# A change to a kernel

A Trainium2 kernel in raw Bass. Each change is traced through the code before it is run; then its result is given, and at the end why.

## The inputs

From the reference program:

~~~python
D_MODEL = 2048
BATCH = 1
SEQ = 256
DEPTH = 1
N_MEM = 256
WIDTH_A = D_MODEL
WIDTH_B = D_MODEL
MIX_WIDTH = WIDTH_A + WIDTH_B
HEAD_DIM = 128
N_HEADS_B = WIDTH_B // HEAD_DIM
CONV_WIDTH_A = 3
CONV_WIDTH_B = 4
LRU_C = 8.0
XATTN_HEADS = 4
XATTN_HEAD_DIM = D_MODEL // XATTN_HEADS
IN_COLS = 4 * WIDTH_A + 2 * WIDTH_B
RMS_EPS = 1e-6
kernel_name = "hymba_shortconv_rglru_memxattn"
_drawn_inputs = setup_inputs
def setup_inputs(seed: int = 0) -> dict:
    key = jax.random.key(seed)
    ks = jax.random.split(key, 24)
    f32 = jnp.float32
    nrm = lambda k, shape, scale: jax.random.normal(k, shape, f32) * scale
    a_base = jax.random.uniform(ks[10], (DEPTH, WIDTH_B), f32, 0.9, 0.999)
    return {
        "x": nrm(ks[0], (BATCH, SEQ, D_MODEL), 1.0),
        "mem": nrm(ks[1], (BATCH, N_MEM, D_MODEL), 1.0),
        "norm_mix_g": 1.0 + nrm(ks[2], (DEPTH, D_MODEL), 0.02),
        "w_in": nrm(ks[3], (DEPTH, D_MODEL, IN_COLS), D_MODEL ** -0.5),
        "conv_a_w": nrm(ks[4], (DEPTH, CONV_WIDTH_A, WIDTH_A), CONV_WIDTH_A ** -0.5),
        "conv_a_b": nrm(ks[5], (DEPTH, WIDTH_A), 0.01),
        "conv_b_w": nrm(ks[6], (DEPTH, CONV_WIDTH_B, WIDTH_B), CONV_WIDTH_B ** -0.5),
        "conv_b_b": nrm(ks[7], (DEPTH, WIDTH_B), 0.01),
        "w_rgate": nrm(ks[8], (DEPTH, N_HEADS_B, HEAD_DIM, HEAD_DIM), HEAD_DIM ** -0.5),
        "b_rgate": nrm(ks[9], (DEPTH, WIDTH_B), 0.01),
        "w_igate": nrm(ks[11], (DEPTH, N_HEADS_B, HEAD_DIM, HEAD_DIM), HEAD_DIM ** -0.5),
        "b_igate": nrm(ks[12], (DEPTH, WIDTH_B), 0.01),
        "lru_lambda": jnp.log(a_base) - jnp.log1p(-a_base),
        "w_out": nrm(ks[13], (DEPTH, MIX_WIDTH, D_MODEL), MIX_WIDTH ** -0.5),
        "norm_x_g": 1.0 + nrm(ks[14], (DEPTH, D_MODEL), 0.02),
        "norm_mem_g": 1.0 + nrm(ks[15], (DEPTH, D_MODEL), 0.02),
        "w_q": nrm(ks[16], (DEPTH, D_MODEL, D_MODEL), D_MODEL ** -0.5),
        "w_kv": nrm(ks[17], (DEPTH, D_MODEL, 2 * D_MODEL), D_MODEL ** -0.5),
        "w_o": nrm(ks[18], (DEPTH, D_MODEL, D_MODEL), D_MODEL ** -0.5),
        "norm_f_g": 1.0 + nrm(ks[19], (D_MODEL,), 0.02),
    }
def setup_inputs(seed=0):
    import zlib
    import numpy as np
    out = dict(_drawn_inputs(seed))
    spreads = {}
    factors = {'norm_mix_g': 3.364,
     'conv_a_b': 43.589,
     'conv_b_b': 57.664,
     'b_rgate': 64.0,
     'b_igate': 64.0,
     'norm_x_g': 28.575,
     'norm_mem_g': 27.149,
     'norm_f_g': 8.526}
    for name, (base, spread) in spreads.items():
        noise = np.random.default_rng([zlib.crc32(name.encode()), seed]).standard_normal(out[name].shape)
        drawn = base * np.exp(spread * noise) if base else spread * noise
        out[name] = __import__('jax').numpy.asarray(drawn.astype(out[name].dtype))
    for name, factor in factors.items():
        out[name] = (out[name] * factor).astype(out[name].dtype)
    return out
~~~

## The kernel

This version passes the check below. Parts that the changes do not touch are left out, as marked.

~~~python
from contextlib import ExitStack
import numpy as np
import concourse.bass as bass
from concourse import mybir
from concourse.alu_op_type import AluOpType as ALU
F32 = mybir.dt.float32
F32R = mybir.dt.float32r
ACT = mybir.ActivationFunctionType
AX_X = mybir.AxisListType.X
P = 128
EPS = 1e-6
LRU_C = 8.0
HEADS = 4
def hybrid_layer(nc, x, mem, norm_mix_g, w_in, conv_a_w, conv_a_b, conv_b_w, conv_b_b,
                 w_rgate, b_rgate, w_igate, b_igate, lru_lambda, w_out,
                 norm_x_g, norm_mem_g, w_q, w_kv, w_o, norm_f_g, out):
    S, D = x.shape[1], x.shape[2]
    M = mem.shape[1]
    assert x.shape[0] == 1 and M == S and S == 2 * P
    TT = S // P
    KD = D // P
    KM = w_out.shape[1] // P
    UW = 1024
    PW = 256
    PK = UW // PW
    PU = KD // PK
    MW = 512
    MK = UW // MW
    MT = PW // P
# ... lines 30 to 33 left out
    PAIRS = D // PW
    NG = D // MW
# ... lines 36 to 38 left out
    U_GO = KM // MK
# ... lines 40 to 48 left out
    xs = x[0].rearrange("(t p) d -> p t d", p=P)
# ... lines 50 to 53 left out
    with ExitStack() as ctx:
        def sb(name, shape, dt=F32, stack=ctx):
            return stack.enter_context(nc.sbuf_tensor(name, shape, dt))
        def sem(name):
            return ctx.enter_context(nc.semaphore(name))
        raw = sb("raw", [P, RING, UW])
        w_hi = sb("w_hi", [P, RING, UW], F32R)
        w_lo = sb("w_lo", [P, RING, UW], F32R)
        xT = sb("xT", [P, KD, 2, S], F32R)
        yT = sb("yT", [P, KM, 2, S], F32R)
        h = sb("h", [P, TT, D])
        memb = sb("memb", [P, TT, D])
# ... lines 66 to 73 stand in the diff
        VN = {n: KD * k for k, n in enumerate(
            ["mix_g", "x_g", "mem_g", "aw0", "aw1", "aw2", "ab", "bw0", "bw1", "bw2", "bw3", "bb", "br", "bi", "lam"])}
# ... lines 76 to 83 stand in the diff
                                  small[:, 38:40], small[:, 40:42])
        s_max, s_nmax, s_sum, s_rsum = small[:, 42:44], small[:, 44:46], small[:, 46:48], small[:, 48:50]
        acc = ctx.enter_context(nc.psum_tensor("acc", [P, 2, 2, 512], F32))
        aux = ctx.enter_context(nc.psum_tensor("aux", [P, 4, 512], F32))
        raw_landed = [sem(f"raw_landed{s}") for s in range(RING)]
        raw_freed = sem("raw_freed")
        wait_carrier = sem("wait_carrier")
        hi_ready = sem("hi_ready")
        units_used = sem("units_used")
# ... lines 93 to 100 stand in the diff
        half_ready = sem("half_ready")
        gate_w_landed, gates_done = sem("gate_w_landed"), sem("gates_done")
        conv_b_step, gb_sig = sem("conv_b_step"), sem("gb_sig")
        gate_sig, tanh_ready = sem("gate_sig"), sem("tanh_ready")
        d1_ready, d_ready, s_ready, q_ready, a_ready = (sem("one_plus_t"), sem("d_ready"), sem("s_ready"),
                                                       sem("q_ready"), sem("a_ready"))
        mult_ready, mult_first, ixc_ready, u_ready = sem("mult_ready"), sem("mult_first"), sem("ixc_ready"), sem("u_ready")
# ... lines 108 to 114 stand in the diff
        pv_done, o_hi, o_lo = sem("pv_done"), sem("o_hi"), sem("o_lo")
        fg_landed, o_squared, f_stat = sem("fg_landed"), sem("o_squared"), sem("f_stat")
        f_ready, stored = sem("f_ready"), sem("stored")
        with ExitStack() as first:
            xn = sb("xn", [P, TT, D], stack=first)
            sp = sb("sp", [P, 8, KD], stack=first)
            junk = sb("junk", [P, 2, D // 2], stack=first)
        with ExitStack() as mixer:
# ... lines 123 to 125 left out
            xb = tile("xb", 3)
            cv = tile("cv", 2)
            xc, g_pre, g_sig = tile("xc"), tile("g_pre"), tile("g_sig")
            t2, ig, dd, ss, qq, aa, va = (tile(n) for n in ("t2", "ig", "dd", "ss", "qq", "aa", "va"))
            gw = sb("gw", [P, 2, MT, P], stack=mixer)
# ... lines 131 to 138 stand in the diff
        qT = sb("qT", [P, HC, S], stack=attention)
        vv = sb("vv", [P, TT, HD], stack=attention)
        pp = sb("pp", [P, TT, M], stack=attention)
        pT = sb("pT", [P, TT, S], stack=attention)
        fg = sb("fg", [P, D], stack=attention)
# ... lines 144 to 153 stand in the diff
                    first_column = sp_.snap(first_column)
                sp_.wait_ge(raw_freed, i * per + c + 1)
                if not isinstance(base, int) and k0 == col == 0:
                    sp_.sem_inc(wait_carrier, 1)
                dst = raw[:, c % RING, :].rearrange("p (k n) -> p k n", k=nk)
                src = w[:, k0:k0 + nk, bass.ds(first_column, width)]
                sp_.dma_start(dst, src).then_inc(raw_landed[c % RING], 16)
# ... lines 161 to 182 left out
            for n in range(NG):
                values(0, 0, U_WO + n * U_V, 0, n * MW, wo_r)
            for k in range(2 * TT):
                t, c = k // 2, k % 2
                sp_.wait_ge(f_ready, k + 1)
                cols = slice(c * (D // 2), (c + 1) * (D // 2))
                sp_.dma_start(outs[:, t, cols], h[:, t, cols]).then_inc(stored, 16)
# ... lines 190 to 214 stand in the diff
                pool.wait_ge(gates_done, i)
                gate_weights(i * MT)
            pool.wait_ge(turn_lo, 3 * KD)
            pool.dma_start(fg[:], norm_f_g.rearrange("(o d) -> o d", o=1).to_broadcast([P, D])).then_inc(fg_landed, 16)
        @block.tensor
        def _(pe):
            def project_unit(i, per, c, src, a, q):
                s = c % RING
                pe.wait_ge(raw_freed, i * per + c + 1 + RING)
                for kk in range(PK):
                    kc = q * PK + kk
                    for m in range(MT):
# ... lines 227 to 229 left out
                        high = (acc[:, a, m, 0:S], wl, src[:, kc, 0, :])
# ... lines 231 to 247 left out
            def turn(src, c):
                for t in range(TT):
                    mm = nc.tensor.transpose(aux[:, c % 4, t * P:(t + 1) * P], src[:, t, c * P:(c + 1) * P], ident[:])
                mm.then_inc(turn_done, 1)
            pe.wait_ge(ident_ready, 1)
            pe.wait_ge(vrows_landed, 16 * 11)
            for k in range(2):
# ... lines 255 to 274 stand in the diff
                                for m in range(MT):
# ... lines 276 to 288 stand in the diff
                            if q == 4:
                                pe.wait_ge(mem_staged, i * 4 + 2 * s + 2)
                            pe.wait_ge(turn_lo, i * 8 + KD + 4 * s + (q - 4) - 3)
                            for t in range(TT):
                                mm = nc.tensor.transpose(aux[:, q - 4, t * P:(t + 1) * P],
                                                         stage[:, t, (q - 4) * P:(q - 3) * P], ident[:])
                            mm.then_inc(turn_done, 1)
            G0 += NG
            pe.wait_ge(turn_lo, 2 * KD)
            for g in range(2):
# ... lines 299 to 305 stand in the diff
                        turn(h, c)
            G0 += 2
            def scores(groups):
                pe.wait_ge(acc_freed, groups + 4)
                for t in range(TT):
# ... lines 311 to 321 left out
            def weigh_values(i, groups):
                pe.wait_ge(pt_ready, i + 1)
                pe.wait_ge(acc_freed, groups + 5)
                for d in range(HC):
                    for mk in range(TT):
                        mm = nc.tensor.matmul(aux[:, 2 + d // 2, (d % 2) * S:(d % 2 + 1) * S],
# ... lines 328 to 335 stand in the diff
                for q in range(U_V):
                    mix_unit(i, per, u + U_KH + q, xT, 0, q, KD)
                    if q == 1:
                        scores(groups)
                    if q == 5:
                        turn_p(head)
            pe.wait_ge(turn_lo, 3 * KD)
            with pe.Fori(0, HEADS - 1) as i:
                queries_values(i, U_HEAD, U_ATT, i * 5 + G0, i)
                for g in range(2):
                    a = 1 - g
                    pe.wait_ge(acc_freed, i * 5 + G0 + 3 + g + 1)
# ... lines 348 to 353 stand in the diff
            for n in range(NG):
                pe.wait_ge(acc_freed, G0 + n + 1)
                for q in range(U_V):
                    if n == 0:
                        pe.wait_ge(o_lo, 2 * ((q * MK) // HC + 1))
# ... lines 359 to 362 left out
        def _(act):
            def high(i, per, c):
                s = c % RING
                act.wait_ge(raw_landed[s], i * (per // RING * 16) + (c // RING + 1) * 16)
# ... lines 367 to 389 stand in the diff
            nc.scalar.activation(sp[:, 1, :], sp[:, 0, :], ACT.Exp, scale=-1.0).then_inc(softplus_act, 1)
# ... lines 391 to 404 stand in the diff
                                                 bias=v_("br", i * MT + m)).then_inc(gate_sig, 1)
# ... lines 406 to 421 stand in the diff
                        act.wait_ge(acc_freed, i * len(KINDS) + 8)
                        nc.scalar.activation(g_sig[:], g_pre[:], ACT.Sigmoid).then_inc(ga_sig, 1)
# ... lines 424 to 433 stand in the diff
                    for q in range(U_GO):
                        c = U_OUT + s * U_GO + q
                        high(i, 2 * U_GO, c + RING)
                        if 5 <= q < 9:
                            k = q - 5
                            turned_high(xT[:, bass.ds(i * 8 + 4 * s + k, 1), 0, :].rearrange("p a b -> p (a b)"),
                                        v_("mem_g", i * 8 + 4 * s + k), i * 8 + KD + 4 * s + k + 1, k)
# ... lines 441 to 453 stand in the diff
                    nc.scalar.activation(h_rt, h_rs, ACT.Sqrt).then_inc(h_stat, 1)
                if c % PU == PU - 1:
                    copy_half(half_k, c // PU, HALVES + NG + 2 + c // PU)
            def softmax(i):
                act.wait_ge(score_max, i * 2 + 2)
                for t in range(TT):
                    nc.scalar.activation(pp[:, t, :], aux[:, 0, t * M:(t + 1) * M], ACT.Exp, bias=s_nmax[:, t:t + 1],
                                         scale=h_sc[:, t:t + 1], accum_out=s_sum[:, t:t + 1]).then_inc(exp_done, 1)
            def queries_values(i, per, u, groups, head):
                for c in range(U_KH + U_V):
# ... lines 464 to 468 left out
                    if c == U_KH + 6:
                        act.wait_ge(p_turned, head + 1)
                        nc.scalar.activation(pT[:].rearrange("p a b -> p (a b)"), aux[:, 1, :], ACT.Copy).then_inc(pt_ready, 1)
                    if c == U_KH + U_V - 1:
                        nc.scalar.activation(vv[:, 0, :], acc[:, 0, 0, :], ACT.Copy).then_inc(v_act, 1)
            def heads_out(head):
                act.wait_ge(pv_done, head + 1)
                for b in range(2):
                    o = oT[:, bass.ds(head * HC + 2 * b, 2), 0, :] if not isinstance(head, int) else \
                        oT[:, head * HC + 2 * b:head * HC + 2 * b + 2, 0, :]
                    nc.scalar.activation(o, aux[:, 2 + b, :].rearrange("p (a b) -> p a b", a=2), ACT.Copy).then_inc(o_hi, 1)
            G0 = HALVES + NG + 2
# ... lines 481 to 490 left out
            for n in range(NG):
                for q in range(U_V):
# ... lines 493 to 497 left out
                    if q == U_V - 1:
                        act.wait_ge(acc_freed, G0 + 3 + n + 3)
                        for t in range(TT):
                            if n + t:
                                act.wait_ge(o_squared, n * 2 + t)
                            nc.scalar.activation(pp[:].rearrange("p a b -> p (a b)"), h[:, t, n * MW:(n + 1) * MW], ACT.Square,
                                                 accum_out=f_ss[:, t, n:n + 1]).then_inc(o_squared, 1)
            act.wait_ge(f_stat, 2)
            nc.scalar.activation(f_rt, f_rs, ACT.Sqrt).then_inc(f_stat, 1)
        @block.vector
        def _(dve):
            v = nc.vector
            def low(i, per, c):
                s = c % RING
                dve.wait_ge(hi_ready, i * per + c + 1)
# ... lines 513 to 560 stand in the diff
            def add_half(dst, a, halves, half_tile, ready=None):
                dve.wait_ge(half_ready, halves)
                v.tensor_tensor(dst, acc[:, a, :, 0:S], half_tile[:], ALU.add).then_inc(acc_freed, 1)
            NK = len(KINDS)
            with dve.Fori(0, PAIRS) as i:
                def freed(g):
                    dve.wait_ge(acc_freed, i * NK + g + 3)
                for c in range(U_PAIR):
                    low(i, U_PAIR, c + RING)
                    if c == 3:
# ... lines 571 to 592 stand in the diff
                        v.scalar_tensor_tensor(out=qq[:], in0=ss[:], scalar=1.0, in1=ss[:], op0=ALU.subtract,
                                               op1=ALU.mult).then_inc(q_ready, 1)
                        v.tensor_scalar(aa[:], ss[:], -2.0, 1.0, ALU.mult, ALU.add).then_inc(a_ready, 1)
# ... lines 596 to 602 stand in the diff
                        dve.wait_ge(ixc_ready, i + 1)
                        v.tensor_tensor(ig[:], ig[:], qq[:], ALU.mult).then_inc(u_ready, 1)
                        dve.wait_ge(u_ready, i + 1)
                        dve.wait_ge(a_ready, i + 1)
# ... lines 607 to 619 stand in the diff
                    if c == 15:
# ... lines 621 to 636 stand in the diff
                        dve.wait_ge(conv_a_step, i * 6 + 6)
                        v.tensor_tensor(conv_a[:], conv_a[:], ba[:], ALU.mult).then_inc(ba_conv, 1)
                    if c == 23:
                        dve.wait_ge(half_ready, i * NK + 6)
                        v.tensor_tensor(g_pre[:], acc[:, 1, :, 0:S], half[:], ALU.add).then_inc(acc_freed, 1)
                        freed(5)
                        dve.wait_ge(ba_conv, i + 1)
                        v.tensor_tensor(va[:], conv_a[:], g_pre[:], ALU.mult).then_inc(ga_silu, 1)
                        dve.wait_ge(ga_silu, i + 1)
                        dve.wait_ge(ga_sig, i + 1)
                        v.tensor_tensor(va[:], va[:], g_sig[:], ALU.mult).then_inc(ya_ready, 1)
                        ky = bass.ds(i * MT, MT)
# ... lines 649 to 663 stand in the diff
                    for q in range(U_GO):
                        c = U_OUT + s * U_GO + q
                        low(i, 2 * U_GO, c + RING)
                        if q == 2:
                            dve.wait_ge(turn_done, i * 8 + KD + 4 * s)
                            for t in range(TT):
                                v.tensor_scalar(stage[:, t, :], memb[:, t, cols], m_rs[:, t:t + 1], None,
                                                ALU.mult).then_inc(mem_staged, 1)
# ... lines 672 to 677 left out
                        if q == U_GO - 1:
                            dve.wait_ge(units_used, i * (2 * U_GO) + c + 1)
                            v.tensor_tensor(h[:, :, cols], acc[:, s], h[:, :, cols], ALU.add).then_inc(acc_freed, 1)
            G0 += NG
            def stat(total, parts, mean, count_sem, first, wait):
                v.tensor_reduce(total, parts, AX_X, ALU.add).then_inc(count_sem, 1)
                dve.wait_ge(count_sem, first + 1)
# ... lines 685 to 691 stand in the diff
                    stat(h_s1, h_ss, h_rs, h_stat, 0, None)
                if c == 3:
                    dve.wait_ge(h_stat, 3)
                    v.reciprocal(h_rs, h_rt).then_inc(h_stat, 1)
                    dve.wait_ge(h_stat, 4)
                    v.tensor_scalar(h_sc, h_rs, SCORE_SCALE, None, ALU.mult).then_inc(h_stat, 1)
# ... lines 698 to 703 left out
            def queries_values(i, per, u, groups, halves, head):
                for c in range(U_KH + U_V):
# ... lines 706 to 709 left out
                    if c == U_KH + 2:
# ... lines 711 to 714 left out
                        v.scalar_tensor_tensor(out=s_nmax, in0=s_max, scalar=-1.0, in1=h_sc, op0=ALU.mult,
                                               op1=ALU.mult).then_inc(score_max, 1)
                    if c == U_KH + 3:
                        dve.wait_ge(exp_done, head * 2 + 2)
                        v.reciprocal(s_rsum, s_sum).then_inc(exp_scale, 1)
                        dve.wait_ge(exp_scale, head * 3 + 1)
                        for t in range(TT):
                            v.tensor_scalar(pp[:, t, :], pp[:, t, :], s_rsum[:, t:t + 1], None, ALU.mult).then_inc(exp_scale, 1)
                    if c == U_KH + U_V - 1:
                        dve.wait_ge(v_act, head + 1)
                        v.tensor_copy(vv[:, 1, :], acc[:, 0, 1, :]).then_inc(acc_freed, 1)
# ... lines 726 to 742 left out
            for n in range(NG):
                for q in range(U_V):
# ... lines 745 to 749 left out
                    if q == U_V - 1:
                        dve.wait_ge(units_used, u + 1)
                        cols = slice(n * MW, (n + 1) * MW)
                        v.tensor_tensor(h[:, :, cols], acc[:, (n + 1) % 2], h[:, :, cols], ALU.add).then_inc(acc_freed, 1)
# ... lines 754 to 756 left out
            v.reciprocal(f_rs, f_rt).then_inc(f_stat, 1)
            dve.wait_ge(f_stat, 4)
            dve.wait_ge(fg_landed, 16)
            for t in range(TT):
                for c in range(2):
                    cols = slice(c * (D // 2), (c + 1) * (D // 2))
                    v.scalar_tensor_tensor(out=h[:, t, cols], in0=h[:, t, cols], scalar=f_rs[:, t:t + 1], in1=fg[:, cols],
                                           op0=ALU.mult, op1=ALU.mult).then_inc(f_ready, 1)
_INS = ['x', 'mem', 'norm_mix_g', 'w_in', 'conv_a_w', 'conv_a_b', 'conv_b_w', 'conv_b_b', 'w_rgate', 'b_rgate',
        'w_igate', 'b_igate', 'lru_lambda', 'w_out', 'norm_x_g', 'norm_mem_g', 'w_q', 'w_kv', 'w_o', 'norm_f_g']
def kernel(**inputs):
# ... lines 768 to 775 left out
    shape = np.shape(inputs["x"])
# ... lines 777 to 780 left out
~~~

## The check

Each version is built for the chip and then run in the instruction-level simulator with its race detector on. The run must end, and the outputs must be finite and agree with the reference within bounds. A version can fail by a data race, a semaphore race, a deadlock, NaN or inf, wrong values, a read of memory that it has not written, or a refusal by the build. The simulator fills memory that was never written with NaN and refuses most reads of bytes that still belong to an earlier tile.

## Change 1, to the kernel above

~~~diff
--- before.py
+++ after.py
@@ -66,8 +66,11 @@
         ident = sb("ident", [P, P])
         vrows = sb("vrows", [P, 2, P])
         vec = sb("vec", [P, 2, P])
-        small = sb("small", [P, 64])
+        small = sb("small", [P, 54 + 2 * PAIRS])
         start = sb("start", [P, 2])
+        TURNS_BEFORE = (range(0, 8), range(8, 12), range(12, 16), ())
+        UNITS_AMID = (7, 11, 15)
+        h_chunks = lambda c: range(min(3 * c, KD), min(3 * c + 3, KD))
         hT = yT[:, 0:KD]
         oT = yT[:, KD:2 * KD]
         vflat = vec[:, :, :].rearrange("p a b -> p (a b)")
@@ -76,8 +79,10 @@
         VN["decay"] = VN["lam"] + KD
         def v_(name, m):
             return vflat[:, VN[name] + m:VN[name] + m + 1] if isinstance(m, int) else vflat[:, bass.ds(m + VN[name], 1)]
-        x_ss, x_rt, x_rs = small[:, 0:2], small[:, 2:4], small[:, 4:6]
-        m_ss, m_rt, m_rs = small[:, 6:8], small[:, 8:10], small[:, 10:12]
+        x_ss, x_ms = small[:, 50:54].rearrange("p (t n) -> p t n", t=2), small[:, 0:2]
+        x_rt, x_rs = small[:, 2:4], small[:, 4:6]
+        m_ss, m_s1 = small[:, 54:54 + 2 * PAIRS].rearrange("p (t n) -> p t n", t=2), small[:, 6:8]
+        m_rt, m_rs = small[:, 8:10], small[:, 10:12]
         h_ss, h_s1, h_rt, h_rs, h_sc = (small[:, 12:20].rearrange("p (t n) -> p t n", t=2), small[:, 20:22],
                                         small[:, 22:24], small[:, 24:26], small[:, 26:28])
         f_ss, f_s1, f_rt, f_rs = (small[:, 28:36].rearrange("p (t n) -> p t n", t=2), small[:, 36:38],
@@ -93,8 +98,9 @@
         acc_freed = sem("acc_freed")
         ident_zero, ident_ready = sem("ident_zero"), sem("ident_ready")
         vrows_landed, vec_turned, vec_ready = sem("vrows_landed"), sem("vec_turned"), sem("vec_ready")
-        softplus_act, softplus_step, softplus_dve = sem("softplus_act"), sem("softplus_step"), sem("softplus_dve")
-        x_landed = [sem(f"x_landed{t}") for t in range(TT)]
+        softplus_act, softplus_pool, softplus_dve = sem("softplus_act"), sem("softplus_pool"), sem("softplus_dve")
+        decay_ready = sem("decay_ready")
+        x_landed = [[sem(f"x_landed{t}{c}") for c in range(2)] for t in range(TT)]
         x_stat, x_scaled = sem("x_stat"), sem("x_scaled")
         turn_done, turn_hi, turn_lo = sem("turn_done"), sem("turn_hi"), sem("turn_lo")
         pads_zero = sem("pads_zero")
@@ -108,7 +114,8 @@
         scanned, gb_silu, yb_ready, yb_hi, yb_lo = sem("scanned"), sem("gb_silu"), sem("yb_ready"), sem("yb_hi"), sem("yb_lo")
         cv_ready, conv_a_step, ba_conv, ga_sig = sem("cv_ready"), sem("conv_a_step"), sem("ba_conv"), sem("ga_sig")
         ga_silu, ya_ready, ya_hi, ya_lo = sem("ga_silu"), sem("ya_ready"), sem("ya_hi"), sem("ya_lo")
-        mem_landed, mem_stat, mem_staged = sem("mem_landed"), sem("mem_stat"), sem("mem_staged")
+        mem_landed, mem_squared, mem_stat, mem_staged = (sem("mem_landed"), sem("mem_squared"), sem("mem_stat"),
+                                                         sem("mem_staged"))
         h_squared, h_stat = sem("h_squared"), sem("h_stat")
         scores_done, score_max, exp_done, exp_scale = sem("scores_done"), sem("score_max"), sem("exp_done"), sem("exp_scale")
         p_turned, pt_ready, v_act = sem("p_turned"), sem("pt_ready"), sem("v_act")
@@ -131,8 +138,7 @@
             ba, ca, conv_a = t2, dd, ss
         with ExitStack() as later:
             stage = sb("stage", [P, TT, MW], stack=later)
-            junk_a = sb("junk_a", [P, D], stack=later)
-            junk_v = sb("junk_v", [P, D], stack=later)
+            junk_a = sb("junk_a", [P, MW], stack=later)
         attention = ctx
         half_k = sb("half_k", [P, MT, S], stack=attention)
         kT = sb("kT", [P, HC, M], stack=attention)
@@ -144,10 +150,10 @@
         block = ctx.enter_context(nc.Block())
         @block.sync
         def _(sp_):
-            for t in range(TT):
-                for c in range(2):
+            for c in range(2):
+                for t in range(TT):
                     sp_.dma_start(h[:, t, c * (D // 2):(c + 1) * (D // 2)],
-                                  xs[:, t, c * (D // 2):(c + 1) * (D // 2)]).then_inc(x_landed[t], 16)
+                                  xs[:, t, c * (D // 2):(c + 1) * (D // 2)]).then_inc(x_landed[t][c], 16)
             def unit(i, per, c, w, k0, nk, base, col, width):
                 first_column = base + col
                 if not isinstance(base, int):
@@ -190,25 +196,36 @@
             sp_.wait_ge(stored, 16 * 2 * TT)
         @block.gpsimd
         def _(pool):
-            at = 0
-            for src in (norm_mix_g, norm_x_g, norm_mem_g, conv_a_w[0], conv_a_b, conv_b_w[0], conv_b_b,
-                        b_rgate, b_igate, lru_lambda):
-                r = src.rearrange("k (m c) -> (k m) c", c=P)
-                n = r.shape[0]
-                done = 0
-                while done < n:
-                    k = min(n - done, P - at % P)
-                    pool.dma_start(vrows[at % P:at % P + k, at // P, :], r[done:done + k, :]).then_inc(vrows_landed, 16)
-                    at, done = at + k, done + k
             pool.memset(ident[:], 0.0).then_inc(ident_zero, 1)
             pool.wait_ge(ident_zero, 1)
             pool.affine_select(out=ident[:], in_=ident[:], compare_op=ALU.not_equal, fill=1.0, base=0,
                                pattern=[[-1, P]], channel_multiplier=1).then_inc(ident_ready, 1)
+            def chain(ins):
+                steps[0] += 1
+                ins.then_inc(softplus_pool, 1)
+                pool.wait_ge(softplus_pool, steps[0])
             def gate_weights(head):
                 heads = slice(head, head + MT) if isinstance(head, int) else bass.ds(head, MT)
                 for k, w in enumerate((w_rgate, w_igate)):
                     pool.dma_start(gw[:, k], w[0, heads].rearrange("m i j -> i m j")).then_inc(gate_w_landed, 16)
             gate_weights(0)
+            z, den, inv, r, r2, poly, neg = (sp[:, k, :] for k in range(1, 8))
+            lam = vflat[:, VN["lam"]:VN["lam"] + KD]
+            steps = [0]
+            pool.wait_ge(softplus_act, 2)
+            chain(nc.gpsimd.tensor_scalar(den, z, 1.0, 2.0, ALU.mult, ALU.add))
+            pool.wait_ge(softplus_dve, 1)
+            chain(nc.gpsimd.tensor_tensor(r, z, inv, ALU.mult))
+            chain(nc.gpsimd.tensor_tensor(r2, r, r, ALU.mult))
+            chain(nc.gpsimd.tensor_scalar(poly, r2, 1.0 / 19, 1.0 / 17, ALU.mult, ALU.add))
+            for k in range(15, 0, -2):
+                chain(nc.gpsimd.tensor_tensor(poly, poly, r2, ALU.mult))
+                chain(nc.gpsimd.tensor_scalar(poly, poly, 1.0, 1.0 / k, ALU.mult, ALU.add))
+            chain(nc.gpsimd.tensor_tensor(poly, poly, r, ALU.mult))
+            chain(nc.gpsimd.tensor_scalar(neg, lam, -1.0, 0.0, ALU.mult, ALU.max))
+            chain(nc.gpsimd.tensor_scalar(neg, neg, LRU_C / 2, 0.0, ALU.mult, ALU.add))
+            chain(nc.gpsimd.tensor_scalar(poly, poly, LRU_C, 0.0, ALU.mult, ALU.add))
+            nc.gpsimd.tensor_tensor(vflat[:, VN["decay"]:VN["decay"] + KD], poly, neg, ALU.add).then_inc(decay_ready, 1)
             pool.wait_ge(units_used, PU)
             pool.dma_start(memb[:], ms).then_inc(mem_landed, 16)
             with pool.Fori(1, PAIRS) as i:
@@ -255,20 +272,23 @@
                 rows_k = P if k == 0 else (15 * KD - P)
                 mm = nc.tensor.transpose(aux[:, 0, k * P:k * P + rows_k], vrows[0:rows_k, k, :], ident[0:rows_k, 0:rows_k])
             mm.then_inc(vec_turned, 1)
-            pe.wait_ge(vec_ready, 1)
-            pe.wait_ge(x_scaled, 2)
-            for c in range(KD):
-                if c >= 4:
-                    pe.wait_ge(turn_lo, c - 3)
-                turn(xn, c)
-            pe.wait_ge(turn_lo, KD)
-            with pe.Fori(0, PAIRS) as i:
+            def pair(i, first):
                 for g in range(len(KINDS)):
                     pe.wait_ge(acc_freed, i * len(KINDS) + g + 1)
                     for q in range(PU):
                         c = g * PU + q
+                        if first and c == 0:
+                            pe.wait_ge(vec_ready, 1)
+                        for k in (TURNS_BEFORE[c] if first and c < PU else ()):
+                            if k % 4 == 0:
+                                pe.wait_ge(x_scaled, 2 * (k // 4 + 1))
+                            if k >= 4:
+                                pe.wait_ge(turn_lo, k - 3)
+                            turn(xn, k)
+                        if first and c < PU:
+                            pe.wait_ge(turn_lo, (c + 1) * PK)
                         project_unit(i, U_PAIR, c, xT, g % 2, q)
-                        if c == 6:
+                        if c == 7:
                             pe.wait_ge(gate_w_landed, i * 32 + 32)
                             pe.wait_ge(conv_b_step, i * 8 + 8)
                             for k in range(2):
@@ -276,13 +296,17 @@
                                     mm = nc.tensor.matmul(aux[:, k, m * S:(m + 1) * S], gw[:, k, m, :], xc[:, m, :],
                                                           start=True, stop=True)
                             mm.then_inc(gates_done, 1)
+            pair(0, True)
+            with pe.Fori(1, PAIRS) as i:
+                pair(i, False)
             G0 = PAIRS * len(KINDS)
             with pe.Fori(0, NG // 2) as i:
                 for s in range(2):
                     pe.wait_ge(acc_freed, i * 2 + G0 + s + 1)
                     for q in range(U_GO):
-                        if s == 0 and q == 0:
+                        if s == 0 and q == KD // MK - 1:
                             pe.wait_ge(ya_lo, PAIRS)
+                        if s == 0 and q == U_GO - 1:
                             pe.wait_ge(yb_lo, PAIRS)
                         mix_unit(i, 2 * U_GO, U_OUT + s * U_GO + q, yT, s, q, KM)
                         if 4 <= q < 8:
@@ -299,7 +323,7 @@
                 pe.wait_ge(acc_freed, G0 + g + 1)
                 for q in range(PU):
                     project_unit(0, 0, U_K0 + g * PU + q, xT, g, q)
-                    for c in (2 * (g * PU + q), 2 * (g * PU + q) + 1):
+                    for c in h_chunks(g * PU + q):
                         if c % 4 == 0:
                             pe.wait_ge(acc_freed, G0 - NG + c // 4 + 3)
                         pe.wait_ge(turn_lo, 2 * KD + c - 3)
@@ -328,8 +352,8 @@
                                               vv[:, mk, d * P:(d + 1) * P], pT[:, mk, :], start=mk == 0, stop=mk == TT - 1)
                 mm.then_inc(pv_done, 1)
             def queries_values(i, per, u, groups, head):
-                pe.wait_ge(acc_freed, groups + 2)
                 for g in range(2):
+                    pe.wait_ge(acc_freed, groups + g + 1)
                     for q in range(PU):
                         project_unit(i, per, u + g * PU + q, hT, g, q)
                 pe.wait_ge(acc_freed, groups + 3)
@@ -348,6 +372,7 @@
                     for q in range(PU):
                         project_unit(i, U_HEAD, U_ATT + U_KH + U_V + g * PU + q, xT, a, q)
                 weigh_values(i, i * 5 + G0)
+                pe.wait_ge(acc_freed, i * 5 + G0 + 7)
             G0 += 5 * (HEADS - 1)
             queries_values(0, 0, U_LAST, G0, HEADS - 1)
             G0 += 3
@@ -367,23 +392,34 @@
                 if c >= RING:
                     act.wait_ge(units_used, i * per + c + 1 - RING)
                 nc.scalar.activation(w_hi[:, s, :], raw[:, s, :], ACT.Copy).then_inc(hi_ready, 1)
-            act.wait_ge(x_landed[0], 32)
-            nc.scalar.activation(junk[:].rearrange("p a b -> p (a b)"), h[:, 0, :], ACT.Square,
-                                 accum_out=x_ss[:, 0:1]).then_inc(x_stat, 1)
-            act.wait_ge(x_stat, 3)
-            nc.scalar.activation(x_rt, x_rs, ACT.Sqrt).then_inc(x_stat, 1)
-            act.wait_ge(x_stat, 5)
-            nc.scalar.activation(xn[:, 0, :], h[:, 0, :], ACT.Copy, scale=x_rs[:, 0:1]).then_inc(x_scaled, 1)
+            at = 0
+            for src in (norm_mix_g, norm_x_g, norm_mem_g, conv_a_w[0], conv_a_b, conv_b_w[0], conv_b_b,
+                        b_rgate, b_igate, lru_lambda):
+                r = src.rearrange("k (m c) -> (k m) c", c=P)
+                done = 0
+                while done < r.shape[0]:
+                    k = min(r.shape[0] - done, P - at % P)
+                    act.dma_start(vrows[at % P:at % P + k, at // P, :], r[done:done + k, :]).then_inc(vrows_landed, 16)
+                    at, done = at + k, done + k
+            for t in range(TT):
+                act.wait_ge(x_landed[t][0], 16)
+                nc.scalar.activation(junk[:, t], h[:, t, 0:D // 2], ACT.Square,
+                                     accum_out=x_ss[:, t, 0:1]).then_inc(x_stat, 1)
+            act.wait_ge(x_stat, 6)
+            nc.scalar.activation(x_rt, x_ms, ACT.Sqrt).then_inc(x_stat, 1)
+            act.wait_ge(x_stat, 8)
+            for c in range(0, D, MW):
+                nc.scalar.activation(xn[:, 1, c:c + MW], h[:, 1, c:c + MW], ACT.Copy,
+                                     scale=x_rs[:, 1:2]).then_inc(x_scaled, 1)
             act.wait_ge(vec_ready, 1)
             high(0, 0, 0)
-            high(0, 0, 1)
             def turned_high(dst, gain, count, bank):
                 act.wait_ge(turn_done, count)
                 nc.scalar.activation(dst, aux[:, bank, 0:S], ACT.Copy, scale=gain).then_inc(turn_hi, 1)
             for c in range(KD):
                 turned_high(xT[:, c, 0, :], v_("mix_g", c), c + 1, c % 4)
-            high(0, 0, 2)
-            high(0, 0, 3)
+                if c in UNITS_AMID:
+                    high(0, 0, UNITS_AMID.index(c) + 1)
             lam = vflat[:, VN["lam"]:VN["lam"] + KD]
             nc.scalar.activation(sp[:, 0, :], lam, ACT.Abs).then_inc(softplus_act, 1)
             act.wait_ge(softplus_act, 1)
@@ -391,14 +427,13 @@
             def copy_half(dst, a, freed):
                 act.wait_ge(acc_freed, freed)
                 nc.scalar.activation(dst[:], acc[:, a, :, S:2 * S], ACT.Copy).then_inc(half_ready, 1)
-            act.wait_ge(softplus_dve, 1)
             with act.Fori(0, PAIRS) as i:
                 for c in range(U_PAIR):
                     high(i, U_PAIR, c + RING)
                     g = c // PU
                     if c % PU == PU - 1:
                         copy_half(half, g % 2, i * len(KINDS) + 2 + g)
-                    if c == 7:
+                    if c == 8:
                         act.wait_ge(gates_done, i + 1)
                         for m in range(MT):
                             nc.scalar.activation(t2[:, m, :], aux[:, 0, m * S:(m + 1) * S], ACT.Sigmoid,
@@ -406,16 +441,24 @@
                             nc.scalar.activation(ig[:, m, :], aux[:, 1, m * S:(m + 1) * S], ACT.Sigmoid,
                                                  bias=v_("bi", i * MT + m)).then_inc(gate_sig, 1)
                         act.wait_ge(gate_sig, i * 4 + 4)
+                        act.wait_ge(decay_ready, 1)
                         for m in range(MT):
                             nc.scalar.activation(t2[:, m, :], t2[:, m, :], ACT.Tanh,
                                                  scale=v_("decay", i * MT + m)).then_inc(tanh_ready, 1)
-                    if c == 8:
+                    if c == 9:
                         act.wait_ge(acc_freed, i * len(KINDS) + 4)
                         nc.scalar.activation(g_sig[:], g_pre[:], ACT.Sigmoid).then_inc(gb_sig, 1)
-                    if c == 11:
+                    if c == 12:
                         act.wait_ge(q_ready, i + 1)
                         nc.scalar.activation(qq[:], qq[:], ACT.Sqrt, scale=-4.0).then_inc(mult_ready, 1)
-                    if c == 14:
+                    if c in (16, 20):
+                        t = (c - 16) // 4
+                        if c == 16:
+                            act.wait_ge(mem_landed, 16)
+                        nc.scalar.activation(aux[:, 2 + t, 0:PW], memb[:, t, bass.ds(i * PW, PW)], ACT.Square,
+                                             accum_out=m_ss[:, t, bass.ds(i, 1)]).then_inc(mem_squared, 1)
+                        act.wait_ge(mem_squared, i * TT + t + 1)
+                    if c == 15:
                         act.wait_ge(yb_ready, i + 1)
                         nc.scalar.activation(yT[:, bass.ds(i * MT + KD, MT), 0, :], qq[:], ACT.Copy).then_inc(yb_hi, 1)
                     if c == 23:
@@ -424,10 +467,7 @@
                         act.wait_ge(ya_ready, i + 1)
                         nc.scalar.activation(yT[:, bass.ds(i * MT, MT), 0, :], va[:], ACT.Copy).then_inc(ya_hi, 1)
             HALVES = PAIRS * len(KINDS)
-            act.wait_ge(ya_lo, PAIRS)
-            act.wait_ge(mem_landed, 16)
-            nc.scalar.activation(junk_a[:], memb[:, 0, :], ACT.Square, accum_out=m_ss[:, 0:1]).then_inc(mem_stat, 1)
-            act.wait_ge(mem_stat, 3)
+            act.wait_ge(mem_stat, 2)
             nc.scalar.activation(m_rt, m_rs, ACT.Sqrt).then_inc(mem_stat, 1)
             with act.Fori(0, NG // 2) as i:
                 for s in range(2):
@@ -441,13 +481,13 @@
                         if q == U_GO - 1:
                             act.wait_ge(acc_freed, i * 2 + HALVES + s + 3)
                             for t in range(TT):
-                                nc.scalar.activation(junk_a[:, 0:MW], h[:, t, bass.ds(i * (2 * MW) + s * MW, MW)], ACT.Square,
+                                nc.scalar.activation(junk_a[:], h[:, t, bass.ds(i * (2 * MW) + s * MW, MW)], ACT.Square,
                                                      accum_out=h_ss[:, t, bass.ds(i * 2 + s, 1)]).then_inc(h_squared, 1)
                                 act.wait_ge(h_squared, i * 4 + 2 * s + t + 1)
             GH = 0
             for c in range(U_KH):
                 high(0, 0, U_K0 + c + RING)
-                for k in (2 * c, 2 * c + 1):
+                for k in h_chunks(c):
                     turned_high(hT[:, k, 0, :], v_("x_g", k), 2 * KD + k + 1, k % 4)
                 if c == 1:
                     act.wait_ge(h_stat, 2)
@@ -513,48 +553,32 @@
                 v.tensor_tensor(w_lo[:, s, :], raw[:, s, :], w_hi[:, s, :].bitcast(F32), ALU.subtract).then_inc(raw_freed, 1)
             v.memset(start[:, 0:1], 0.0).then_inc(raw_freed, RING)
             v.memset(start[:, 1:2], 0.0).then_inc(acc_freed, 2)
+            for t in range(TT):
+                dve.wait_ge(x_landed[t][1], 16)
+                v.tensor_tensor_reduce(xn[:, t, 0:D // 2], h[:, t, D // 2:D], h[:, t, D // 2:D], 1.0, 0.0, ALU.mult,
+                                       ALU.add, x_ss[:, t, 1:2]).then_inc(x_stat, 1)
+            dve.wait_ge(x_stat, 4)
+            v.tensor_tensor(x_ms, x_ss[:, :, 0], x_ss[:, :, 1], ALU.add).then_inc(x_stat, 1)
+            dve.wait_ge(x_stat, 5)
+            v.tensor_scalar(x_ms, x_ms, 1.0 / D, EPS, ALU.mult, ALU.add).then_inc(x_stat, 1)
+            dve.wait_ge(x_stat, 7)
+            v.reciprocal(x_rs, x_rt).then_inc(x_stat, 1)
+            dve.wait_ge(x_stat, 8)
+            for c in range(0, D, MW):
+                v.tensor_scalar(xn[:, 0, c:c + MW], h[:, 0, c:c + MW], x_rs[:, 0:1], None, ALU.mult).then_inc(x_scaled, 1)
             dve.wait_ge(vec_turned, 1)
             v.tensor_copy(vflat[:, 0:15 * KD], aux[:, 0, 0:15 * KD]).then_inc(vec_ready, 1)
-            dve.wait_ge(x_landed[1], 32)
-            v.tensor_tensor_reduce(xn[:, 1, :], h[:, 1, :], h[:, 1, :], 1.0, 0.0, ALU.mult, ALU.add,
-                                   x_ss[:, 1:2]).then_inc(x_stat, 1)
-            dve.wait_ge(x_stat, 2)
-            v.tensor_scalar(x_rs, x_ss, 1.0 / D, EPS, ALU.mult, ALU.add).then_inc(x_stat, 1)
-            dve.wait_ge(x_stat, 4)
-            v.reciprocal(x_rs, x_rt).then_inc(x_stat, 1)
-            dve.wait_ge(x_stat, 5)
-            v.tensor_scalar(xn[:, 1, :], h[:, 1, :], x_rs[:, 1:2], None, ALU.mult).then_inc(x_scaled, 1)
             low(0, 0, 0)
-            low(0, 0, 1)
             def turned_low(dst, hi, gain, count, bank):
                 dve.wait_ge(turn_hi, count)
                 v.scalar_tensor_tensor(out=dst, in0=aux[:, bank, 0:S], scalar=gain, in1=hi.bitcast(F32),
                                        op0=ALU.mult, op1=ALU.subtract).then_inc(turn_lo, 1)
             for c in range(KD):
                 turned_low(xT[:, c, 1, :], xT[:, c, 0, :], v_("mix_g", c), c + 1, c % 4)
-            low(0, 0, 2)
-            low(0, 0, 3)
-            steps = [0]
-            def chain(ins):
-                steps[0] += 1
-                ins.then_inc(softplus_step, 1)
-                dve.wait_ge(softplus_step, steps[0])
-            z, den, r, r2, poly, neg = (sp[:, k, :] for k in range(1, 7))
-            lam = vflat[:, VN["lam"]:VN["lam"] + KD]
-            dve.wait_ge(softplus_act, 2)
-            chain(v.tensor_scalar(den, z, 2.0, None, ALU.add))
-            chain(v.reciprocal(r2, den))
-            chain(v.tensor_tensor(r, z, r2, ALU.mult))
-            chain(v.tensor_tensor(r2, r, r, ALU.mult))
-            chain(v.tensor_scalar(poly, r2, 1.0 / 19, None, ALU.mult))
-            for k in range(17, 1, -2):
-                chain(v.scalar_tensor_tensor(out=poly, in0=poly, scalar=1.0 / k, in1=r2, op0=ALU.add, op1=ALU.mult))
-            chain(v.scalar_tensor_tensor(out=poly, in0=poly, scalar=1.0, in1=r, op0=ALU.add, op1=ALU.mult))
-            chain(v.tensor_scalar(neg, lam, -1.0, 0.0, ALU.mult, ALU.max))
-            chain(v.tensor_scalar(neg, neg, LRU_C / 2, None, ALU.mult))
-            v.scalar_tensor_tensor(out=vflat[:, VN["decay"]:VN["decay"] + KD], in0=poly, scalar=LRU_C, in1=neg,
-                                   op0=ALU.mult, op1=ALU.add).then_inc(softplus_dve, 1)
-            dve.wait_ge(softplus_dve, 1)
+                if c in UNITS_AMID:
+                    low(0, 0, UNITS_AMID.index(c) + 1)
+            dve.wait_ge(softplus_pool, 1)
+            v.reciprocal(sp[:, 3, :], sp[:, 2, :]).then_inc(softplus_dve, 1)
             v.memset(xb[:, :, 0:3], 0.0).then_inc(pads_zero, 1)
             v.memset(cv[:, :, 0:2], 0.0).then_inc(pads_zero, 1)
             dve.wait_ge(pads_zero, 2)
@@ -571,22 +595,25 @@
                         add_half(xb[:, :, 3:S + 3], 0, i * NK + 1, half)
                         freed(0)
                     if c in (3, 4):
-                        m = c - 3
-                        v.tensor_scalar(xc[:, m, :], xb[:, m, 0:S], v_("bw0", i * MT + m), v_("bb", i * MT + m),
-                                        ALU.mult, ALU.add).then_inc(conv_b_step, 1)
-                        for k in range(1, 4):
-                            dve.wait_ge(conv_b_step, i * 8 + 4 * m + k)
-                            v.scalar_tensor_tensor(out=xc[:, m, :], in0=xb[:, m, k:k + S], scalar=v_(f"bw{k}", i * MT + m),
-                                                   in1=xc[:, m, :], op0=ALU.mult, op1=ALU.add).then_inc(conv_b_step, 1)
+                        for k in range(2 * (c - 3), 2 * (c - 3) + 2):
+                            for m in range(MT):
+                                if k == 0:
+                                    v.tensor_scalar(xc[:, m, :], xb[:, m, 0:S], v_("bw0", i * MT + m),
+                                                    v_("bb", i * MT + m), ALU.mult, ALU.add).then_inc(conv_b_step, 1)
+                                else:
+                                    dve.wait_ge(conv_b_step, i * 8 + MT * (k - 1) + m + 1)
+                                    v.scalar_tensor_tensor(out=xc[:, m, :], in0=xb[:, m, k:k + S],
+                                                           scalar=v_(f"bw{k}", i * MT + m), in1=xc[:, m, :],
+                                                           op0=ALU.mult, op1=ALU.add).then_inc(conv_b_step, 1)
                     if c == 7:
                         dve.wait_ge(half_ready, i * NK + 2)
                         v.tensor_tensor(g_pre[:], acc[:, 1, :, 0:S], half[:], ALU.add).then_inc(acc_freed, 1)
-                    if c == 8:
+                    if c == 9:
                         dve.wait_ge(tanh_ready, i * 2 + 2)
                         v.tensor_scalar(dd[:], t2[:], 1.0, None, ALU.add).then_inc(d1_ready, 1)
                         dve.wait_ge(d1_ready, i + 1)
                         v.reciprocal(dd[:], dd[:]).then_inc(d_ready, 1)
-                    if c == 10:
+                    if c == 11:
                         dve.wait_ge(d_ready, i + 1)
                         v.tensor_tensor(ss[:], t2[:], dd[:], ALU.mult).then_inc(s_ready, 1)
                         dve.wait_ge(s_ready, i + 1)
@@ -596,7 +623,7 @@
                         v.tensor_tensor(ig[:], ig[:], xc[:], ALU.mult).then_inc(ixc_ready, 1)
                     if c == 11:
                         add_half(va[:], 0, i * NK + 3, half)
-                    if c == 12:
+                    if c == 13:
                         dve.wait_ge(mult_ready, i + 1)
                         v.memset(qq[:, :, 0:1], 1.0).then_inc(mult_first, 1)
                         dve.wait_ge(mult_first, i + 1)
@@ -607,13 +634,13 @@
                         for m in range(MT):
                             v.tensor_tensor_scan(dd[:, m, :], aa[:, m, :], ig[:, m, :], 0.0, ALU.mult,
                                                  ALU.add).then_inc(scanned, 1)
-                    if c == 13:
+                    if c == 14:
                         dve.wait_ge(gb_sig, i + 1)
                         v.tensor_tensor(g_pre[:], g_pre[:], g_sig[:], ALU.mult).then_inc(gb_silu, 1)
                         dve.wait_ge(gb_silu, i + 1)
                         dve.wait_ge(scanned, i * 2 + 2)
                         v.tensor_tensor(qq[:], dd[:], g_pre[:], ALU.mult).then_inc(yb_ready, 1)
-                    if c == 14:
+                    if c == 15:
                         ky = bass.ds(i * MT + KD, MT)
                         dve.wait_ge(yb_hi, i + 1)
                         v.tensor_tensor(yT[:, ky, 1, :], qq[:], yT[:, ky, 0, :].bitcast(F32), ALU.subtract).then_inc(yb_lo, 1)
@@ -621,16 +648,19 @@
                         add_half(ca[:], 1, i * NK + 4, half)
                         freed(3)
                         v.tensor_tensor(cv[:, :, 2:S + 2], ca[:], va[:], ALU.mult).then_inc(cv_ready, 1)
-                    if c in (16, 17):
-                        m = c - 16
-                        dve.wait_ge(cv_ready, i + 1)
-                        v.tensor_scalar(conv_a[:, m, :], cv[:, m, 0:S], v_("aw0", i * MT + m), v_("ab", i * MT + m),
-                                        ALU.mult, ALU.add).then_inc(conv_a_step, 1)
-                        for k in range(1, 3):
-                            dve.wait_ge(conv_a_step, i * 6 + 3 * m + k)
-                            v.scalar_tensor_tensor(out=conv_a[:, m, :], in0=cv[:, m, k:k + S],
-                                                   scalar=v_(f"aw{k}", i * MT + m), in1=conv_a[:, m, :], op0=ALU.mult,
-                                                   op1=ALU.add).then_inc(conv_a_step, 1)
+                    if c in (16, 17, 18):
+                        k = c - 16
+                        if k == 0:
+                            dve.wait_ge(cv_ready, i + 1)
+                        for m in range(MT):
+                            if k == 0:
+                                v.tensor_scalar(conv_a[:, m, :], cv[:, m, 0:S], v_("aw0", i * MT + m),
+                                                v_("ab", i * MT + m), ALU.mult, ALU.add).then_inc(conv_a_step, 1)
+                            else:
+                                dve.wait_ge(conv_a_step, i * 6 + MT * (k - 1) + m + 1)
+                                v.scalar_tensor_tensor(out=conv_a[:, m, :], in0=cv[:, m, k:k + S],
+                                                       scalar=v_(f"aw{k}", i * MT + m), in1=conv_a[:, m, :],
+                                                       op0=ALU.mult, op1=ALU.add).then_inc(conv_a_step, 1)
                     if c == 19:
                         add_half(ba[:], 0, i * NK + 5, half)
                         freed(4)
@@ -649,15 +679,13 @@
                         dve.wait_ge(ya_hi, i + 1)
                         v.tensor_tensor(yT[:, ky, 1, :], va[:], yT[:, ky, 0, :].bitcast(F32), ALU.subtract).then_inc(ya_lo, 1)
             G0 = PAIRS * NK
-            dve.wait_ge(ya_lo, PAIRS)
-            dve.wait_ge(mem_landed, 16)
-            v.tensor_tensor_reduce(junk_v[:], memb[:, 1, :], memb[:, 1, :], 1.0, 0.0, ALU.mult, ALU.add,
-                                   m_ss[:, 1:2]).then_inc(mem_stat, 1)
-            dve.wait_ge(mem_stat, 2)
-            v.tensor_scalar(m_rs, m_ss, 1.0 / D, EPS, ALU.mult, ALU.add).then_inc(mem_stat, 1)
+            dve.wait_ge(mem_squared, PAIRS * TT)
+            v.tensor_reduce(m_s1, m_ss, AX_X, ALU.add).then_inc(mem_stat, 1)
+            dve.wait_ge(mem_stat, 1)
+            v.tensor_scalar(m_rs, m_s1, 1.0 / D, EPS, ALU.mult, ALU.add).then_inc(mem_stat, 1)
+            dve.wait_ge(mem_stat, 3)
+            v.reciprocal(m_rs, m_rt).then_inc(mem_stat, 1)
             dve.wait_ge(mem_stat, 4)
-            v.reciprocal(m_rs, m_rt).then_inc(mem_stat, 1)
-            dve.wait_ge(mem_stat, 5)
             with dve.Fori(0, NG // 2) as i:
                 for s in range(2):
                     cols = bass.ds(i * (2 * MW) + s * MW, MW)
@@ -685,7 +713,7 @@
                 v.tensor_scalar(mean, total, 1.0 / D, EPS, ALU.mult, ALU.add).then_inc(count_sem, 1)
             for c in range(U_KH):
                 low(0, 0, U_K0 + c + RING)
-                for k in (2 * c, 2 * c + 1):
+                for k in h_chunks(c):
                     turned_low(hT[:, k, 1, :], hT[:, k, 0, :], v_("x_g", k), 2 * KD + k + 1, k % 4)
                 if c == 0:
                     dve.wait_ge(h_squared, 2 * NG)
~~~

### Trace

1. Hunks, in order.
- `small` grows to 54 + 2·8 = 70 columns; `TURNS_BEFORE`, `UNITS_AMID` and `h_chunks` are new.
- `x_ss`, `x_ms`, `m_ss`, `m_s1` get new columns.
- New semaphores `softplus_pool`, `decay_ready`, `mem_squared`; `x_landed` becomes 2×2.
- `junk_v` is dropped and `junk_a` shrinks.
- Sync loads `x` column half first.
- The `vrows` DMAs move from Pool to ACT, and the softplus chain moves from DVE to Pool.
- PE moves the turns of `xn` into pair 0 and the gates to c == 7, and splits the waits on `ya_lo`/`yb_lo`. The turns of `h` go in threes, and the waits on `acc_freed` in the head loop change.
- ACT and DVE each square column halves, and `xn` is scaled in four column pieces per row tile. The `memb` squares go inside the pair loop, through `aux` banks 2 and 3.
- The DVE convolutions interleave `m`, and later steps shift by one unit.

2. Columns of `small`: `s_rsum` ends at 50, `x_ss` takes 50:54, `m_ss` takes 54:70, and `m_s1` and `x_ms` reuse 6:8 and 0:2. Nothing overlaps.

3. `vrows` DMAs: the row counts are 16, 16, 16, 48, 16, 64, 16, 16, 16, 16. The 64 starts at 112 and splits in two. That makes 11 DMAs, and PE waits for `16 * 11`, which is every one of them.

4. `x_stat`: two ACT squares and two DVE reductions give 4. DVE waits 4 and adds (5), waits 5 and forms the mean (6). ACT waits 6 and takes the root (7). DVE waits 7 and takes the reciprocal (8). Both engines wait 8. Each wait needs every increment issued so far, so the mix of engines does no harm. The DVE scratch in `xn[:, t, 0:D // 2]` is overwritten only after 8.

5. `x_scaled`: can PE's wait be met by the wrong increments? DVE does, for c = 0, 512, 1024, 1536, `v.tensor_scalar(xn[:, 0, c:c + MW], ...).then_inc(x_scaled, 1)`. ACT does the same columns of `xn[:, 1, ...]`, with `.then_inc(x_scaled, 1)` on the same semaphore. There are eight increments, four per engine, and after `x_stat` reaches 8 nothing orders one engine's pieces against the other's. PE waits in `pair(0, True)`:
- k = 0: `pe.wait_ge(x_scaled, 2 * (k // 4 + 1))` is 2.
- k = 4: 4. k = 8: 6. k = 12: 8.

The value 2 is meant as one DVE piece plus one ACT piece. It is equally met by DVE's first two pieces with none of ACT's, or by two of ACT's. PE then runs `turn(xn, 0)`, which transposes `src[:, t, 0:P]` for t = 0 and t = 1. With two DVE increments, the read of `xn[:, 1, 0:128]` has no order against ACT's write.

6. Does another wait close this? Before turn 0 PE waits `ident_ready`, `vrows_landed`, `acc_freed` ≥ 1 and `vec_ready` ≥ 1. DVE raises `vec_ready` after its four scalings in queue order. That bears on DVE only; ACT's scalings are issued before `act.wait_ge(vec_ready, 1)` and raise nothing else. So the `vec_ready` wait puts four DVE increments ahead of turn 0, and `x_scaled` may stand at 4 with no ACT piece finished. Step 5 understated it: the waits for 2 and for 4 can both pass without ACT. At k = 8, value 6 proves only two ACT pieces where three are needed for columns 1024 to 1535. Only value 8 is exact.

7. Could `turn_lo` help for k ≥ 4? `pe.wait_ge(turn_lo, k - 3)` follows `turn_hi`, which ACT raises from `turned_high` after its scalings in its strict FIFO. So by k = 4 ACT has been through its copies. Turns 0 to 3 have no such wait. The fault stands at the first wait, and its first four turns are exposed.

8. Timing: by the Trainium skill's page on the Vector engine, fp32 SBUF `tensor_scalar` can run at two elements per cycle. ScalarE runs at one element per cycle with a larger fixed cost. DVE reaching 2 before ACT reaches 1 is close, and the later `vec_ready` wait gives ACT some time. The data may well come out right, but the count does not cover ACT's piece.

9. Pool chain and reused bytes: `sp` belongs to `first`, whose bytes the mixer tiles take over. `z` to `neg` are rows 1 to 7. If the left-out lines hold only `half` before `xb`, `sp` lies under the end of `ig` and the start of `dd`. ACT writes `ig` before `act.wait_ge(decay_ready, 1)`, but the piece under `ig` is about row 0, which only ACT's Exp reads. `dd` is written after `tanh_ready`, behind `decay_ready`. The exact layout rests on unseen lines. The series gives r·Σ r2^j/(2j+1) up to 1/19, as before.

10. Turn order in pair 0: unit 0 takes turns 0 to 7 and waits `turn_lo` 4. Unit 1 takes 8 to 11 and waits 8, unit 2 takes 12 to 15 and waits 12, unit 3 waits 16. ACT and DVE produce unit 1 after chunk 7, whose turn precedes unit 0's matmuls. No cycle forms.

11. `mem_squared`: t = 0 waits 2i + 1 and t = 1 waits 2i + 2, and DVE waits for all 16. Banks 2 and 3 are not used by the gates, which take 0 and 1. PE's transposes of `stage` into them follow `mem_staged`, behind that total.

12. `ya_lo` at q == 7: k-tiles 14 and 15 come from pair 7. Earlier tiles are covered by `acc_freed` ≥ 49, which DVE raises in pair 7 after pair 6's `ya_lo`. `yb_lo` at q == 15 covers tiles 30 and 31 likewise. `h_chunks` gives 3 chunks per unit, so all 16 are out by unit 5. The interleaved convolution counts `conv_b_step` i·8 + 2(k−1) + m + 1 match the issue order.

13. **Weighing**: one fault is found, and it comes at PE's first use of `xn`: `x_scaled` is raised by two unordered engines and awaited at partial totals 2, 4 and 6, of which 2 and 4 can be met with no ACT piece. The unordered read of `xn[:, 1, 0:128]` is its consequence, so a data race report is the near alternative. Ambiguity in the semaphore is taken as the root, so the forecast is a semaphore race.

Verdict before the run: it fails with a semaphore race (chance of passing: 6 in 100).

### Result

The version failed with a data race.

~~~text
RaceCondition: Single-core race (core 0)
READ(xn) without proper synchronization with prior op WRITE(xn) which is Activation instruction #15, but this READ is only synchronized with Activation instructions through #14.
Prior Instruction I-3844 : ACT Activation wait:S[x_stat]>=8 out=[dt.float32@xn_set+2048:[[4096, 128], [1, 512]]] in=[dt.float32@h_set+2048:[[4096, 128], [1, 512]], 0, dt.float32@small_set+5:[[70, 128], [1, 1]], 0] func=ActivationFunctionType.Copy  update:S[x_scaled]++1
Current Instruction I-937 :  PE Matmult out=[dt.float32@aux_set+128:[[2048, 128], [1, 128]]] in=[dt.float32@ident_set:[[128, 128], [1, 128]], dt.float32@xn_set+2048:[[4096, 128], [1, 128]]] start_tensor_calc=True stop_tensor_calc=True is_transpose=True tile_size=(128, 128) tile_position=(0, 0)  update:S[turn_done]++1
~~~

## Trying a fix

Step 5 found it: `x_scaled` sums DVE's and ACT's pieces, so I-937 transposes `xn` at offset 2048 unordered against ACT's I-3844, ACT instruction #15, as the message says. One count per row tile, awaited separately for every four turns, supplies the order and keeps the pieces overlapped.

~~~diff
--- before.py
+++ after.py
@@ -102,5 +102,5 @@
         decay_ready = sem("decay_ready")
         x_landed = [[sem(f"x_landed{t}{c}") for c in range(2)] for t in range(TT)]
-        x_stat, x_scaled = sem("x_stat"), sem("x_scaled")
+        x_stat, x_scaled = sem("x_stat"), [sem(f"x_scaled{t}") for t in range(TT)]
         turn_done, turn_hi, turn_lo = sem("turn_done"), sem("turn_hi"), sem("turn_lo")
         pads_zero = sem("pads_zero")
@@ -282,5 +282,6 @@
                         for k in (TURNS_BEFORE[c] if first and c < PU else ()):
                             if k % 4 == 0:
-                                pe.wait_ge(x_scaled, 2 * (k // 4 + 1))
+                                for t in range(TT):
+                                    pe.wait_ge(x_scaled[t], k // 4 + 1)
                             if k >= 4:
                                 pe.wait_ge(turn_lo, k - 3)
@@ -411,5 +412,5 @@
             for c in range(0, D, MW):
                 nc.scalar.activation(xn[:, 1, c:c + MW], h[:, 1, c:c + MW], ACT.Copy,
-                                     scale=x_rs[:, 1:2]).then_inc(x_scaled, 1)
+                                     scale=x_rs[:, 1:2]).then_inc(x_scaled[1], 1)
             act.wait_ge(vec_ready, 1)
             high(0, 0, 0)
@@ -566,5 +567,5 @@
             dve.wait_ge(x_stat, 8)
             for c in range(0, D, MW):
-                v.tensor_scalar(xn[:, 0, c:c + MW], h[:, 0, c:c + MW], x_rs[:, 0:1], None, ALU.mult).then_inc(x_scaled, 1)
+                v.tensor_scalar(xn[:, 0, c:c + MW], h[:, 0, c:c + MW], x_rs[:, 0:1], None, ALU.mult).then_inc(x_scaled[0], 1)
             dve.wait_ge(vec_turned, 1)
             v.tensor_copy(vflat[:, 0:15 * KD], aux[:, 0, 0:15 * KD]).then_inc(vec_ready, 1)
~~~

Each semaphore now has one raising engine, whose pieces finish in order, so a count of n proves columns up to 512n of its row tile; turns k to k + 3 need exactly k // 4 + 1. Later increments follow the counted ones. The cost is one more semaphore. No cycle is added, since all four pieces of each tile precede any wait on PE's turns. The remaining risk is a later fault hidden by this early one, likely where `sp` overlaps mixer tiles. Chance of passing: 84 in 100.

The patched version passed the check.

The run confirms that the two counts order ACT's and DVE's pieces before PE's turns; no run was made on a chip. The patch cures the fault and gives up only one more semaphore: the four-piece overlap stays, and no printed line needs the same mending. The forecast's worry that `sp` overlaps mixer tiles rested on left-out lines; the check reported nothing there.

## Why change 1 failed

A count shared by two unordered producers of four pieces each proves nothing about a given one up to 4, n - 4 of its pieces above that, and all only at 8. This comes from the code and the message. Before the change each engine raised `x_scaled` once and PE waited for 2, the full total.

On a chip the engines are parallel and ordered only by semaphores, so PE could transpose an unscaled tile when ACT lags: real harm, dependent on timing, not run.

The trace in hindsight. Steps 5 and 6 found the cause and the pair. The error is in step 13, which ranked "Ambiguity in the semaphore" as the root and forecast a semaphore race, with the data race as "the near alternative". It left out step 6: the `vec_ready` wait already puts four DVE increments ahead of turn 0, so the waits for 2 and 4 are met by those and are not ambiguous there. Here the count is too low for the memory read that it guards, and the check's own class for two accesses to the same memory that nothing orders fits step 5's finding exactly.

Step 7 is sound. It narrows the end of step 6, whose counts for 4 and 6 hold for `x_scaled` taken alone. With `turn_lo` awaited as well, only turns 0 to 3 are exposed.

To carry over. When a change splits work between two engines that raise one semaphore, check whether each partial wait can be met while a piece that the guarded read needs is still missing; if it can, by increments that an earlier wait already proves (here the one on `vec_ready`), and no other wait orders that piece before the read, expect a data race on that buffer.
